# A change to a kernel

A Trainium2 kernel in Tile. Each change is traced through the code before it is run; then its result is given, and at the end why.

## The inputs

From the reference program:

~~~python
D_MODEL = 1024
BATCH = 1
SEQ = 2048
DEPTH = 1
DEC_BATCH = 8
DEC_SEQ = 1
PAST_LEN = 16384
PAGE_SIZE = 128
N_META = 16
POOL_WIDTH = D_MODEL // 2
POOL_WINDOWS = (2, 4, 8, 16)
POOL_GROUPS = len(POOL_WINDOWS)
POOL_GROUP_IN = POOL_WIDTH // POOL_GROUPS
POOL_GROUP_OUT = D_MODEL // POOL_GROUPS
POOL_HIST = max(POOL_WINDOWS) - 1
SSM_WIDTH = D_MODEL // 2
SSM_GROUP_CH = 16
SSM_GROUPS = SSM_WIDTH // SSM_GROUP_CH
SSM_STATE = 64
D_FF = 2816
CONV_W = 3
RMS_EPS = 1e-6
DT_MIN = 1e-3
DT_MAX = 1e-1
IN_COLS = POOL_WIDTH + SSM_WIDTH + 2 * D_MODEL
kernel_name = "hybrid_pool_s5_convffn_decode_step"
_first_inputs = setup_inputs
_narrow_inputs = setup_inputs
~~~

The reference program's inputs, by name, type and shape:

~~~text
x_prompt: float32 [1, 2048, 1024]
x_sample: float32 [8, 1, 1024]
state_pool: float32 [1, 8, 15, 512]
state_ssm_re: float32 [1, 8, 32, 64]
state_ssm_im: float32 [1, 8, 32, 64]
state_conv: float32 [1, 8, 2, 2816]
meta_tokens: float32 [16, 1024]
norm1_g: float32 [1, 1024]
w_in: float32 [1, 1024, 3072]
pool_w: float32 [1, 4, 128, 256]
pool_scale: float32 [1, 1024]
ssm_A_re: float32 [1, 32, 64]
ssm_A_im: float32 [1, 32, 64]
ssm_log_dt: float32 [1, 32]
ssm_B_re: float32 [1, 32, 64, 16]
ssm_B_im: float32 [1, 32, 64, 16]
ssm_C_re: float32 [1, 32, 16, 64]
ssm_C_im: float32 [1, 32, 16, 64]
ssm_D: float32 [1, 512]
w_glu: float32 [1, 512, 2048]
w_out: float32 [1, 1024, 1024]
norm2_g: float32 [1, 1024]
w_up: float32 [1, 1024, 5632]
conv_w: float32 [1, 3, 2816]
conv_b: float32 [1, 2816]
w_down: float32 [1, 2816, 1024]
norm_f_g: float32 [1024]
~~~

## The kernel

This version passes the check below. Parts that the changes do not touch are left out, as marked.

~~~python
import math
from contextlib import ExitStack
import concourse.bass as bass
import concourse.tile as tile
from concourse import mybir
from concourse.masks import make_identity
from concourse._compat import with_exitstack
F32 = mybir.dt.float32
F32R = mybir.dt.float32r
BF16 = mybir.dt.bfloat16
I32 = mybir.dt.int32
AF = mybir.ActivationFunctionType
ALU = mybir.AluOpType
MUL, ADD, SUB, MAX = ALU.mult, ALU.add, ALU.subtract, ALU.max
PSUM = bass.MemoryType.PSUM
DRAM = bass.MemoryType.DRAM
P = 128
D = 1024
KT = 8
DFF = 2816
NF = 22
NMETA = 16
NS = 8
EPS = 1e-6
G = 32
TC = 8
NCH = 258
UC = 16 + NCH
YC = 8 + NCH
MAGIC = 12582912.0
PIECES = [(0, 280), (280, 664), (664, 1048), (1048, 1432), (1432, 1816), (1816, 2072)]
PARTS = [(0, 1), (2, 3, 4, 5)]
SKIP = 14
NG = 2072 - SKIP
GP_PIECES = [(0, 266), (266, 650), (650, 1034), (1034, 1418), (1418, 1802), (1802, 2058)]
# ... lines 36 to 41 stand in the diff
    return math.ldexp(round(math.ldexp(m, n)), e - n)
INV2PI = 0.15915494309189535
C1 = _bits(INV2PI, 12)
C2 = _bits(INV2PI - C1, 12)
C3 = INV2PI - C1 - C2
LN2H = _bits(math.log(2.0), 12)
LN2L = math.log(2.0) - LN2H
@with_exitstack
def hybrid_kernel(ctx, tc, x_prompt, x_sample, state_pool, state_re, state_im, state_conv, meta,
                  norm1_g, w_in, pool_w, pool_scale, A_re, A_im, log_dt, B_re, B_im, C_re, C_im,
                  ssm_D, w_glu, w_out, norm2_g, w_up, conv_w, conv_b, w_down, norm_f_g,
                  y_p, y_s, pool_p, re_p, im_p, conv_p, pool_s, re_s, im_s, conv_s,
                  dbg=None, stop=None):
    nc = tc.nc
    V, S, T, GP = nc.vector, nc.scalar, nc.tensor, nc.gpsimd
    dma, gdma = nc.sync.dma_start, nc.gpsimd.dma_start
# ... lines 58 to 60 left out
    w_in, w_glu, w_out, w_up, w_down = w_in[0], w_glu[0], w_out[0], w_up[0], w_down[0]
    pool_w = pool_w[0]
    def pool(name, bufs=1, space=None, side=None):
        kw = dict(name=name, bufs=bufs)
        if space is not None:
            kw["space"] = space
        if side is not None:
            kw["side"] = side
        if space is not DRAM:
            kw["reuse_waits"] = "tile"
        return tc.tile_pool(**kw)
    const = ctx.enter_context(pool("const"))
    wctx = ctx.enter_context(ExitStack())
    wpool = wctx.enter_context(pool("wpool", side="right"))
    psum = ctx.enter_context(pool("psum", space=PSUM))
    dram = ctx.enter_context(pool("dram", space=DRAM))
    def bank(tag, name):
        return psum.tile([P, 512], F32, tag=tag, name=name, bufs=4)
    U1 = dram.tile([512, TC, UC], F32, name="U1")
    Y1 = dram.tile([512, TC, YC], F32, name="Y1")
    UP = dram.tile([512, 16 + 2064], F32, name="UP")
    PD = dram.tile([D, NG], F32, name="PD")
    GS = dram.tile([D, NG], F32, name="GS")
    TZ = dram.tile([G, P, P], F32, name="TZ")
# ... lines 85 to 91 stand in the diff
    colv = const.tile([P, 112], F32, name="colv")
    c_scale, c_cb, c_cw = 16, 24, 46
    warm = const.tile([P, 1], F32, name="warm")
    S.activation(warm, ident[:, 0:1], AF.Square)
    def col(i):
        return colv[:, i:i + 1]
    def split(raw, hi, lo, eng=None):
        S.copy(hi, raw)
        return (eng or V).tensor_tensor(lo, raw, hi.bitcast(F32), op=SUB)
    def load_w(srcs, name):
        raw = wpool.tile([P, 1024], F32, tag="raw", name=f"raw_{name}", bufs=2)
        hi = wpool.tile([P, 1024], F32R, tag="whi", name=f"whi_{name}", bufs=3)
        lo = wpool.tile([P, 1024], F32R, tag="wlo", name=f"wlo_{name}", bufs=3)
        n = 0
        for a, k, src in srcs:
            c = src.shape[-1]
            dst = raw[:, 0:k * (1024 // k)].rearrange("p (k c) -> p k c", k=k)[:, :, a:a + c]
            dma(dst, src)
        split(raw, hi, lo)
        return hi, lo
    def mm3(ps, wh, wl, xh, xl, start, stop):
        T.matmul(ps, wh, xh, start=start, stop=False)
        T.matmul(ps, wh, xl, start=False, stop=False)
        T.matmul(ps, wl, xh, start=False, stop=stop)
    def rest_parts(x, src, r):
        S.copy(x[:, :, 0:r], src)
        V.tensor_tensor(x[:, :, 32:32 + r], src, x[:, :, 0:r].bitcast(F32), op=SUB)
    def rest_products(ps, x, wh, wl, start, stop):
        if not stop:
            T.matmul(ps[0:64, :], x, wh, start=start, stop=False)
        T.matmul(ps[0:32, :], x[:, 0:32], wl, start=False, stop=False)
        if stop:
            T.matmul(ps[0:64, :], x, wh, start=False, stop=True)
    def rest_add(pl, x, ps, r, name):
        t = pl.tile([32, 512], F32, tag="rest", name=f"rest_{name}", bufs=1)[0:r]
        S.copy(t, ps[32:32 + r, :])
        V.tensor_tensor(x, ps[0:r, :], x, op=ADD)
        V.tensor_tensor(x, t, x, op=ADD)
    def rsqrt(pl, out, ss, n, name):
        v = pl.tile([P, 8], F32, tag="rs_v", name=f"rv_{name}", bufs=2)[:, :n]
        h = pl.tile([P, 8], F32, tag="rs_h", name=f"rh_{name}", bufs=2)[:, :n]
        t = pl.tile([P, 8], F32, tag="rs_t", name=f"rt_{name}", bufs=2)[:, :n]
        iy = pl.tile([P, 8], I32, tag="rs_i", name=f"ri_{name}", bufs=2)[:, :n]
        V.tensor_scalar(v, ss, 1.0 / D, EPS, op0=MUL, op1=ADD)
        V.tensor_scalar(h, v, -0.5, None, op0=MUL)
        V.tensor_scalar(iy, v.bitcast(I32), 1, None, op0=ALU.logical_shift_right)
# ... lines 138 to 143 left out
    def transpose_split(src, m, hi, lo, off, name):
        for q in range(2):
            ps = bank("B", f"ptr_{name}_{q}")
            v = ps.rearrange("p (k c) -> p k c", k=4)
            for k in range(4):
                kt = 4 * q + k
                T.transpose(v[:, k, 0:m], src[0:m, kt * P:(kt + 1) * P], ident[0:m, 0:m])
            dst = hi[:, 4 * q:4 * q + 4, off:off + m]
            S.copy(dst, v[:, :, 0:m])
            V.tensor_tensor(lo[:, 4 * q:4 * q + 4, off:off + m], v[:, :, 0:m], dst.bitcast(F32), op=SUB)
    gsc = ctx.enter_context(ExitStack())
    h1pool = gsc.enter_context(pool("h1pool"))
    evac = gsc.enter_context(pool("evac"))
    h0ctx = ExitStack()
    h0pool = h0ctx.enter_context(pool("h0pool"))
    hT = []
    for j, (a, b) in enumerate(PIECES):
        hp = h0pool if j in PARTS[0] else h1pool
        hT.append((hp.tile([P, KT, b - a], F32R, name=f"hTh{j}"), hp.tile([P, KT, b - a], F32R, name=f"hTl{j}")))
    usp = evac.tile([P, 4, NS], F32, name="usp")
    ssum = evac.tile([P, 4, NS], F32, name="ssum")
    psamp = evac.tile([16, 512], F32, name="psamp")
    xctx = ExitStack()
    xpool = xctx.enter_context(pool("xpool", side="right"))
    g1B = xpool.tile([P, D], F32, name="g1B")
    def norm_piece(j):
        a, b = PIECES[j]
        tiles = []
        off = 0
        if j == 0:
            tiles.append((0, 24, None))
            off = 24
        while off < b - a:
            tiles.append((off, P, a + off - 24))
            off += P
        ss = xpool.tile([P, 4], F32, tag="ss", name=f"ss_{j}", bufs=2)
        rs = xpool.tile([P, 4], F32, tag="rs", name=f"rs_{j}", bufs=2)
        xs = []
        if j == 0:
            V.memset(ss[:, 0:1], 1.0)
        for i, (o, m, p0) in enumerate(tiles):
            xt = xpool.tile([P, D], F32, tag="xt", name=f"xt_{j}_{i}", bufs=4)
            if p0 is None:
# ... lines 187 to 189 left out
            else:
                dma(xt, x_prompt[p0:p0 + P, :])
            junk = xpool.tile([P, D], BF16, tag="junk", name=f"junk_{j}_{i}", bufs=1)
            S.activation(junk[0:m], xt[0:m], AF.Square, accum_out=ss[0:m, i:i + 1])
            xs.append(xt)
        if j == 0:
            dma(g1B, norm1_g[0].partition_broadcast(P))
        rsqrt(xpool, rs[:, 0:len(tiles)], ss[:, 0:len(tiles)], len(tiles), f"n1_{j}")
        for i, (o, m, p0) in enumerate(tiles):
# ... lines 199 to 203 left out
    def proj(ps, w, j, skip=0):
        hi, lo = w
        xh, xl = hT[j]
# ... lines 207 to 212 left out
    def u_ssm(m, j, w):
# ... lines 214 to 228 left out
        else:
            nch = n // TC
            c0 = 16 + (a - 8) // TC
# ... lines 232 to 234 left out
    def u_pool(m, j, w):
# ... lines 236 to 240 left out
        rows = UP[m * P:(m + 1) * P, :]
# ... lines 242 to 262 left out
    vrow = xpool.tile([P, P], F32, tag="sr", name="vrow", bufs=2)
# ... lines 264 to 281 left out
    for r0 in range(0, 352, P):
        n = min(P, 352 - r0)
        sr = xpool.tile([P, P], F32, tag="sr", name=f"sr_{r0}", bufs=2)
# ... lines 285 to 308 left out
    def pool_d(g, j):
# ... lines 310 to 317 left out
        while step < w:
            nxt = gpool.tile([P, 400], F32, tag=f"s{step % 3}", name=f"s_{g}_{j}_{step}", bufs=1)
            lo = 2 * step - 1
# ... lines 321 to 335 left out
    def gate_pool(g, part):
        pr = gpool.tile([P, 256], F32, tag="pwr", name=f"pwr_{g}_{part}", bufs=1)
        ph = gpool.tile([P, 256], F32R, tag="pwh", name=f"pwh_{g}_{part}", bufs=2)
        pl = gpool.tile([P, 256], F32R, tag="pwl", name=f"pwl_{g}_{part}", bufs=2)
# ... lines 340 to 342 left out
        for j in PARTS[part]:
# ... lines 344 to 346 left out
            for i in range(2):
# ... lines 348 to 355 left out
                c0 = a + skip - SKIP
                nc.scalar.dma_start(PD[m * P:(m + 1) * P, c0:c0 + n], sg[:, 0:n])
                yield
    def gate_ssm(m, part):
        w = w_in_tile(16 + m, f"gs{part}_{m}")
        for j in PARTS[part]:
# ... lines 362 to 368 left out
            c0 = a + skip - SKIP
# ... lines 370 to 384 left out
    def ssm_setup():
# ... lines 386 to 395 left out
        for i, dst in enumerate((lr, li)):
# ... lines 397 to 415 left out
        dt, th, mg = t32("dt"), t32("th"), t32("mg")
        exp(dt, ld)
        V.tensor_tensor(th, li, dt, op=MUL)
        V.tensor_tensor(er, lr, dt, op=MUL)
# ... lines 420 to 422 left out
        R = tp.tile([P, G, 9], F32, name="R")
# ... lines 424 to 430 left out
        tl, A, s, ph, pl = t32("tl"), t32("A"), t32("s"), t32("ph"), t32("pl")
        V.tensor_copy(thr, th)
        tH = thr.bitcast(F32)
        V.tensor_tensor(tl, th, tH, op=SUB)
# ... lines 435 to 438 left out
        V.tensor_scalar(A, tH, C1, None, op0=MUL)
        frac(A, er)
        V.tensor_scalar(s, th, C3, None, op0=MUL)
        V.scalar_tensor_tensor(s, tl, C2, s, op0=MUL, op1=ADD)
        V.scalar_tensor_tensor(s, tH, C2, s, op0=MUL, op1=ADD)
        V.scalar_tensor_tensor(s, tl, C1, s, op0=MUL, op1=ADD)
        V.tensor_scalar(ph, A, 768.0, None, op0=ADD)
        V.tensor_scalar(ph, ph, 768.0, None, op0=SUB)
        V.tensor_tensor(A, A, ph, op=SUB)
        V.tensor_tensor(pl, A, s, op=ADD)
        ph8, pl8 = t32("ph8"), t32("pl8")
        V.tensor_scalar(ph8, ph, 8.0, None, op0=MUL)
        frac(ph8, er)
        V.tensor_scalar(pl8, pl, 8.0, None, op0=MUL)
# ... lines 453 to 489 left out
        V.tensor_tensor(den, lr, lr, op=MUL)
        V.tensor_tensor(t, li, li, op=MUL)
        V.tensor_tensor(den, den, t, op=ADD)
        V.reciprocal(den, den)
        V.tensor_scalar(nr, ar, 1.0, None, op0=SUB)
        V.tensor_tensor(qr, nr, lr, op=MUL)
        V.tensor_tensor(t, ai, li, op=MUL)
        V.tensor_tensor(qr, qr, t, op=ADD)
        V.tensor_tensor(qr, qr, den, op=MUL)
        V.tensor_tensor(qi, ai, lr, op=MUL)
        V.tensor_tensor(t, nr, li, op=MUL)
        V.tensor_tensor(qi, qi, t, op=SUB)
        V.tensor_tensor(qi, qi, den, op=MUL)
# ... lines 503 to 509 left out
        V.tensor_tensor(cr, cr, ct, op=SUB)
        V.tensor_tensor(ci, Y[:, :, 1:9], qrb, op=MUL)
        V.tensor_tensor(ct, X[:, :, 1:9], qib, op=MUL)
        V.tensor_tensor(ci, ci, ct, op=ADD)
# ... lines 514 to 523 left out
        for c in range(2):
            rows = slice(c * P, (c + 1) * P)
# ... lines 526 to 541 left out
        V.tensor_tensor(AH, AH, hs, op=ADD)
# ... lines 543 to 550 left out
        for _ in gate_ssm(m, 0):
            pass
    for g in range(4):
        for _ in gate_pool(g, 0):
# ... lines 555 to 557 left out
    BA = wk.tile([P, G, 16], F32, name="BA")
# ... lines 559 to 561 left out
    for dst, src in ((BA, B_re), (BB, B_im)):
        for i in range(2):
            dma(dst[i * 64:(i + 1) * 64], src[0].rearrange("g n p -> n g p"))
    for dst, src in ((CA, C_re), (CB, C_im)):
# ... lines 566 to 573 left out
    def wt(g, shape, tag, bufs=1):
        return wk.tile(shape, F32, tag=tag, name=f"{tag}_{g}", bufs=bufs)
# ... lines 576 to 579 left out
        GP.tensor_tensor(dst, dst, t, op=op)
# ... lines 581 to 619 left out
        V.tensor_tensor(cosT, c1, c2, op=MUL)
        V.tensor_tensor(tt, s1, s2, op=MUL)
        V.tensor_tensor(cosT, cosT, tt, op=SUB)
        tu = wt(g, [P, 17, 16], "tu")
        GP.tensor_tensor(sinT, s1, c2, op=MUL)
        GP.tensor_tensor(tu, c1, s2, op=MUL)
        GP.tensor_tensor(sinT, sinT, tu, op=ADD)
        h.update(u=u, tp=tp_, kc=kc, co=cosT.rearrange("p a b -> p (a b)")[:, 0:NCH], si=sinT.rearrange("p a b -> p (a b)")[:, 0:NCH])
    def ssm_states(g):
        h = held[g]
        u, co, si = h["u"], h.pop("co"), h.pop("si")
# ... lines 631 to 639 left out
        V.tensor_tensor(ga, pc, co, op=MUL)
        turned(gb, pc)
        V.tensor_tensor(ga, ga, gb, op=SUB)
# ... lines 643 to 653 left out
        py = bank("B", f"pyo_{g}")
# ... lines 655 to 687 left out
    for c in range(2):
        rows = slice(c * P, (c + 1) * P)
# ... lines 690 to 710 left out
    def z_piece(j):
# ... lines 712 to 715 left out
        c0 = 10 + (a + o - 10) // TC
# ... lines 717 to 736 left out
    def glu(i, w, js):
        wh, wl = w
        for j in js:
# ... lines 740 to 756 left out
            GP.tensor_tensor(m[:, 0:n], m[:, 0:n], gt[:, 0:n], op=MUL)
# ... lines 758 to 760 left out
    for i, _ in enumerate(units):
# ... lines 762 to 766 left out
    wo = octx.enter_context(pool("wo"))
    zs = zctx.enter_context(pool("zs", side="right"))
    zy = zctx.enter_context(pool("zy2", side="right"))
    wo_ = [[wo.tile([P, KT, 512], F32R, name=f"wo{n}0") for n in "hl"]]
    wo.tile([P, 64], F32, name="wo_gap")
    wo_.append([wo.tile([P, KT, 512], F32R, name=f"wo{n}1") for n in "hl"])
    def w_out_tile(i):
        raw = zs.tile([P, D], F32, tag="raw", name=f"wor_{i}", bufs=2)
        dma(raw, w_out[i * P:(i + 1) * P, :])
        for h in range(2):
            split(raw[:, 512 * h:512 * (h + 1)], wo_[h][0][:, i, :], wo_[h][1][:, i, :])
# ... lines 778 to 783 left out
    for i in range(2, KT):
        glu(i, glu_w(i), range(6))
        w_out_tile(i - 2)
    for i in range(6, KT):
# ... lines 788 to 791 left out
    upA = fctx.enter_context(pool("upA", side="right"))
    bctx = ExitStack()
    bpool = bctx.enter_context(pool("bpool", side="right"))
    nctx = ExitStack()
    ost = nctx.enter_context(pool("ost", side="right"))
    osc = nctx.enter_context(pool("osc", side="right"))
    pctx = ExitStack()
    osm = pctx.enter_context(pool("osm", side="right"))
    MGv = [t.rearrange("(k p) c -> p k c", p=P) for t in MG]
    H2v = H2.rearrange("(k p) c -> p k c", p=P)
    g2B = osc.tile([P, D], F32, name="g2B")
    begun, last_add = [], [None]
    me = osm.tile([P, KT, 64], F32R, name="me")
    V.memset(me.bitcast(F32), 0.0)
    def later(dst, src):
        with tc.issue_after(begun[0]):
            return dma(dst, src)
    def out_products(j):
        a, b = GP_PIECES[j]
        tiles = col_tiles(j)
        ss = osc.tile([P, 4], F32, tag="ss", name=f"oss_{j}", bufs=2)
        rs = osc.tile([P, 4], F32, tag="rs", name=f"ors_{j}", bufs=2)
        if j == 0:
            V.memset(ss[:, 0:1], 1.0)
        x2 = []
        for t, (o, r, p0) in enumerate(tiles):
            mt = osm.tile([P, KT, P], F32, tag="mt", name=f"mt_{j}_{t}", bufs=4)
            m = mt[:, :, 0:r]
            if p0 is None:
                begun.append(dma(m, MGv[j][:, :, o:o + r]).ins)
            else:
                later(m, MGv[j][:, :, o:o + r])
            if p0 is None:
                rest_parts(me, m, r)
            else:
                mh = osm.tile([P, KT, P], F32R, tag="mh", name=f"mh_{j}_{t}", bufs=2)
                ml = osm.tile([P, KT, P], F32R, tag="ml", name=f"ml_{j}_{t}", bufs=2)
                split(m, mh, ml)
            xt = osc.tile([P, D], F32, tag="x2", name=f"x2_{j}_{t}", bufs=4)
            if p0 is None:
                later(xt[0:8], x_sample)
                later(xt[8:10], meta[14:16, :])
            else:
                later(xt, x_prompt[p0:p0 + P, :])
            x2.append(xt)
            acc = [bank("A", f"po_{j}_{t}_{h}") for h in range(2)]
            if p0 is None:
                for h in range(2):
                    for k in range(KT):
                        rest_products(acc[h], me[:, k, :], wo_[h][0][:, k, :], wo_[h][1][:, k, :], k == 0, k == KT - 1)
                    rest_add(ost, xt[0:r, h * 512:(h + 1) * 512], acc[h], r, f"o{h}")
            else:
                for h in range(2):
                    for k in range(KT):
                        wH, wL = wo_[h][0][:, k, :], wo_[h][1][:, k, :]
                        T.matmul(acc[h], mh[:, k, :], wH, start=k == 0, stop=False)
                        T.matmul(acc[h], mh[:, k, :], wL, start=False, stop=False)
                        T.matmul(acc[h], ml[:, k, :], wH, start=False, stop=k == KT - 1)
                    c = slice(h * 512, (h + 1) * 512)
                    last_add[0] = V.tensor_tensor(xt[:, c], acc[h], xt[:, c], op=ADD)
            dma(X2D[a + o:a + o + r, :], xt[0:r])
            jk = osc.tile([P, D], BF16, tag="junk", name=f"ojk_{j}_{t}", bufs=1)
            S.activation(jk[0:r], xt[0:r], AF.Square, accum_out=ss[0:r, t:t + 1])
        return ss, rs, x2
    def out_norm(j, ss, rs, x2):
        a = GP_PIECES[j][0]
        tiles = col_tiles(j)
        if j == 0:
# ... lines 860 to 866 stand in the diff
            V.scalar_tensor_tensor(xs[0:r], x2[t][0:r], rs[0:r, t:t + 1], g2B[0:r], op0=MUL, op1=MUL)
            ht = ost.tile([P, KT, P], F32, tag="ht", name=f"ht_{j}_{t}", bufs=2)
            for q in range(2):
                ps = bank("B", f"pn2_{j}_{t}_{q}")
                v = ps.rearrange("p (k c) -> p k c", k=4)
# ... lines 872 to 880 stand in the diff
            return bpool.tile([P, 4, NH], F32, tag="B", name=f"{name}_{s}", bufs=5)
        b11, b21, b12, b22, t = bt("b11"), bt("b21"), bt("b12"), bt("b22"), bt("bt")
        for dst, k0, c in ((b11, 0, c0), (b12, 0, c0 + NH), (b22, 4, c0 + NH), (b21, 4, c0)):
            dma(dst, H2v[:, k0:k0 + 4, c:c + NH])
        ops = {}
        made = []
        def sp(key, src):
            i = SLOTS[(7 * s + len(ops)) % 8]
            x = (xe if i == 7 else xc).tile([P, 2, 4, NH], F32R, tag=f"x{i}", name=f"x{key}_{s}", bufs=1)
            split(src, x[:, 0], x[:, 1], GP if s == 0 and key in (2, 5) else V)
            ops[key] = (x[:, 0], x[:, 1])
        GP.tensor_tensor(t, b12, b11, op=SUB)
        GP.tensor_tensor(b12, b22, b12, op=SUB)
        def make(key):
            if key in ops:
                return ops[key]
            if key == 6:
                made.append(V.tensor_tensor(b11, b22, t, op=SUB))
            if key == 4:
                GP.tensor_tensor(b11, b21, b11, op=SUB)
            sp(key, {1: b11, 6: b11, 7: b12, 5: t, 3: b22, 4: b11, 2: b21}[key])
            return ops[key]
        make.made = made
        return make
    def w_ops(s, f):
        r1 = upA.tile([P, KT, P], F32, tag="r", name=f"wr1_{s}_{f}", bufs=4)
        r2 = upA.tile([P, KT, P], F32, tag="r", name=f"wr2_{s}_{f}", bufs=4)
        later(r1, w_up[:, f * P:(f + 1) * P].rearrange("(k p) c -> p k c", p=P))
        later(r2, w_up[:, DFF + f * P:DFF + (f + 1) * P].rearrange("(k p) c -> p k c", p=P))
        ops = {}
        def sp(key, src):
            hi = fw.tile([P, 4, P], F32R, tag="wh", name=f"wh{key}_{s}_{f}", bufs=9)
            lo = fw.tile([P, 4, P], F32R, tag="wl", name=f"wl{key}_{s}_{f}", bufs=9)
            split(src, hi, lo)
            ops[key] = (hi, lo)
        def st(name):
            return upA.tile([P, 4, P], F32, tag=name, name=f"w{name}_{s}_{f}", bufs=2)
        a11, a12, a21, a22 = r1[:, 0:4, :], r1[:, 4:8, :], r2[:, 0:4, :], r2[:, 4:8, :]
        s2, s3, s4 = st("S2"), st("S3"), st("S4")
        GP.tensor_tensor(s3, a11, a21, op=SUB)
        s1 = a21
        GP.tensor_tensor(s1, a21, a22, op=ADD)
        GP.tensor_tensor(s2, s1, a11, op=SUB)
        GP.tensor_tensor(s4, a12, s2, op=SUB)
        srcs = {1: a11, 6: s2, 7: s3, 5: s1, 3: s4, 4: a22, 2: a12}
        def make(key):
            if key not in ops:
                sp(key, srcs[key])
            return ops[key]
        return make
    def ft(tag, name, bufs=1):
        return fs.tile([P, NH], F32, tag=tag, name=name, bufs=bufs)
    def up(s, f, X, W):
        n = 2 * NH
        nm = f"{s}_{f}"
        pr = {}
        for key in ORDER:
            p_ = psum.tile([P, 512], F32, tag="AB"[key % 2], name=f"pu{key}_{nm}", bufs=4)
            for k in range(4):
                mm3(p_[:, 0:NH], W[key][0][:, k, :], W[key][1][:, k, :], X[key][0][:, k, :], X[key][1][:, k, :], k == 0, k == 3)
            pr[key] = p_[:, 0:NH]
        g = fs.tile([P, n + 2], F32, tag="g", name=f"g_{nm}", bufs=2)
        v = fs.tile([P, n], F32, tag="v", name=f"v_{nm}", bufs=2)
        off = 0 if s == 0 else 2
        if s:
            GP.tensor_copy(g[:, 0:2], hist[:, :, f])
        s1, s16, t, s5 = ft("s1", f"s1_{nm}"), ft("s16", f"s16_{nm}"), ft("t", f"t_{nm}"), ft("s5", f"s5_{nm}")
        S.copy(s1, pr[1])
        V.tensor_tensor(g[:, off:off + NH], pr[2], s1, op=ADD)
        V.tensor_tensor(s16, pr[6], s1, op=ADD)
        S.copy(s5, pr[5])
        V.tensor_tensor(s1, pr[5], s16, op=ADD)
        V.tensor_tensor(g[:, off + NH:off + n], pr[3], s1, op=ADD)
# ... lines 954 to 997 stand in the diff
    out_norm(4, *out_products(4))
    rest = out_products(5)
    octx.close()
    lctx = ExitStack()
    xc = lctx.enter_context(pool("xc"))
    with tc.high_priority(offset=120):
        for key in ORDER[:3]:
            mk(key)
    tc.add_manual_dep(last_add[0].ins, mk.made[0].ins.name,
                      mybir.DependencyInfo(mybir.DependencyClass.NoSync, mybir.DependencyReason.DATA),
                      reason="the next phase's first operands do not wait behind the last sum")
    pctx.close()
    fw = lctx.enter_context(pool("fw"))
    with tc.high_priority(offset=120):
        for key in ORDER[:3]:
            mw(key)
        mk(ORDER[3])
        mw(ORDER[3])
    out_norm(5, *rest)
# ... lines 1017 to 1022 stand in the diff
        X = {}
        for f in range(NF):
            if s or f:
                mw = w_ops(s, f)
            W = {}
            for key in ORDER:
                if f == 0:
                    X[key] = mk(key)
                W[key] = mw(key)
            if s == NSB - 1 and f == 0:
# ... lines 1033 to 1041 stand in the diff
        T.transpose(pq[0:88, 0:P], gsamp[:, 4 * q:4 * q + 4, :].rearrange("p b f -> p (b f)"), ident)
        so = ft("s1", f"so_{q}")
        V.tensor_copy(so[0:88, 0:P], pq[0:88, 0:P])
        for i in range(4):
            dma(conv_s[0, 4 * q + i, 1, :].rearrange("(f p) -> f p", p=P), so[i * NF:(i + 1) * NF, 0:P])
    pq = bank("B", "pgp")
    T.transpose(pq[0:44, 0:P], hist.rearrange("p k f -> p (k f)"), ident)
    so = ft("s1", "sop")
    V.tensor_copy(so[0:44, 0:P], pq[0:44, 0:P])
    dma(conv_p[0, 0].rearrange("k (f p) -> (k f) p", p=P), so[0:44, 0:P])
# ... lines 1052 to 1060 stand in the diff
        V.tensor_tensor(s0, s0, s1, op=ADD)
        rsqrt(ds_, rs[:, 0:n], s0, n, f"nf_{name}")
        for j, (x, r, dst) in enumerate(tiles):
            if scaled and j % 2:
                S.activation(x[0:r], x[0:r], AF.Copy, scale=rs[0:r, j:j + 1])
            elif scaled:
# ... lines 1067 to 1156 stand in the diff
        'norm1_g', 'w_in', 'pool_w', 'pool_scale', 'ssm_A_re', 'ssm_A_im', 'ssm_log_dt', 'ssm_B_re', 'ssm_B_im',
        'ssm_C_re', 'ssm_C_im', 'ssm_D', 'w_glu', 'w_out', 'norm2_g', 'w_up', 'conv_w', 'conv_b', 'w_down', 'norm_f_g']
_OUTS = [(1, 2048, 1024), (8, 1, 1024), (1, 1, 15, 512), (1, 1, 32, 64), (1, 1, 32, 64), (1, 1, 2, 2816),
         (1, 8, 15, 512), (1, 8, 32, 64), (1, 8, 32, 64), (1, 8, 2, 2816)]
def kernel(**inputs):
    import numpy as _np
    import concourse.bacc as _bacc
    import concourse.tile as _tile
    from concourse import mybir as _mybir
    from concourse.bass_utils import run_bass_kernel_spmd as _run
    nc = _bacc.Bacc("TRN2", target_bir_lowering=False, num_devices=1)
    arrays, args = {}, []
    for name in _INS:
        a = _np.ascontiguousarray(inputs[name])
        arrays[f"in_{name}_dram"] = a
        args.append(nc.dram_tensor(f"in_{name}_dram", a.shape, _mybir.dt.from_np(a.dtype), kind="ExternalInput").ap())
    for i, shape in enumerate(_OUTS):
        args.append(nc.dram_tensor(f"out_{i}_dram", shape, F32, kind="ExternalOutput").ap())
# ... lines 1175 to 1178 left out
~~~

## The check

Each version is built for the chip and then run in the instruction-level simulator with its race detector on. The run must end, and the outputs must be finite and agree with the reference within bounds. A version can fail by a data race, a semaphore race, a deadlock, NaN or inf, wrong values, a read of memory that it has not written, or a refusal by the build. The simulator fills memory that was never written with NaN and refuses most reads of bytes that still belong to an earlier tile. Tile gives a tile its slot at its first write; tiles of one tag take their slots in the order in which the code first writes them, while other ready work may be reordered; a deadlock over slots is found when the kernel is built.

## Change 1, to the kernel above

~~~diff
--- before.py
+++ after.py
@@ -36,6 +36,7 @@
 NH = 344
 NSB = 3
 NU = 2 * NH * NSB
+NT = 1024
 WIN = (2, 4, 8, 16)
 def _bits(x, n):
     m, e = math.frexp(x)
@@ -85,7 +86,7 @@
     MG = [dram.tile([D, b - a], F32, name=f"MG{j}") for j, (a, b) in enumerate(GP_PIECES)]
     X2D = dram.tile([NG, D], F32, name="X2D")
     H2 = dram.tile([D, NU], F32, name="H2")
-    AT = dram.tile([DFF, NU], F32, name="AT")
+    SD = [dram.tile([DFF // 2, n, NT], F32, name=f"SD{i}") for i, n in enumerate((2, 2, 3))]
     ident = const.tile([P, P], F32, name="ident")
     make_identity(nc, ident)
     stT = const.tile([P, NS, 2, NF], F32, name="stT")
@@ -860,7 +861,7 @@
             later(g2B, norm2_g[0].partition_broadcast(P))
             zpad = ost.tile([P, KT, NU - NG], F32, name="zpad")
             GP.memset(zpad, 0.0)
-            gdma(H2v[:, :, NG:NU], zpad)
+            gdma(H2v[:, :, 0:NU - NG], zpad)
         rsqrt(osc, rs[:, 0:len(tiles)], ss[:, 0:len(tiles)], len(tiles), f"n2_{j}")
         for t, (o, r, p0) in enumerate(tiles):
             xs = ost.tile([P, D], F32, tag="xs", name=f"xs_{j}_{t}", bufs=1)
@@ -872,9 +873,17 @@
                 for k in range(4):
                     T.transpose(v[:, k, 0:r], xs[0:r, (4 * q + k) * P:(4 * q + k + 1) * P], ident[0:r, 0:r])
                 S.copy(ht[:, 4 * q:4 * q + 4, 0:r], v[:, :, 0:r])
-            dma(H2v[:, :, a + o:a + o + r], ht[:, :, 0:r])
+            if p0 is None:
+                parts = ((0, NS, NH), (NS, r, 6))
+            else:
+                m = min(max(336 - p0, 0), r)
+                parts = ((0, m, p0 + 8), (m, r, p0 + m + 16))
+            for i0, i1, c in parts:
+                if i1 > i0:
+                    dma(H2v[:, :, c:c + i1 - i0], ht[:, :, i0:i1])
     hist = upA.tile([P, 2, NF], F32, name="hist")
     gsamp = upA.tile([P, NS, NF], F32, name="gsamp")
+    asamp = upA.tile([P, NF, NS], F32, name="asamp")
     def b_tiles(s):
         c0 = 2 * NH * s
         def bt(name):
@@ -954,44 +963,83 @@
         V.tensor_tensor(t, pr[7], s16, op=ADD)
         GP.tensor_tensor(v[:, NH:n], t, s5, op=ADD)
         V.tensor_tensor(v[:, 0:NH], pr[4], t, op=ADD)
-        if s < NSB - 1:
-            GP.tensor_copy(hist[:, :, f], g[:, off + n - 2:off + n])
+        GP.tensor_copy(hist[:, :, f], g[:, off + n - 2:off + n])
+        c = fs.tile([P, n], F32, tag="c", name=f"c_{nm}", bufs=2)
+        if s == 0:
+            S.copy(gsamp[:, :, f], g[:, NH:NH + 8])
+            GP.tensor_copy(g[:, NH + 6:NH + 8], g[:, NH - 2:NH])
+            def at(i):
+                return bass.AP(tensor=g.tensor, offset=g.offset + 6 + i, ap=[list(g.ap[0]), [NH, 2], [1, NH - 8]])
+            cv = c.rearrange("p (h c) -> p h c", h=2)[:, :, 8:]
         else:
-            GP.tensor_copy(hist[:, :, f], g[:, off + n - 8:off + n - 6])
-        o = 10 if s == 0 else 0
-        m = n - o
-        h0 = 8 if s == 0 else 0
-        c = fs.tile([P, n], F32, tag="c", name=f"c_{nm}", bufs=2)
-        S.activation(c[:, o:n], g[:, h0:h0 + m], AF.Identity, scale=col(c_cw + f), bias=col(c_cb + f))
-        V.scalar_tensor_tensor(c[:, o:n], g[:, h0 + 1:h0 + 1 + m], col(c_cw + NF + f), c[:, o:n], op0=MUL, op1=ADD)
-        V.scalar_tensor_tensor(c[:, o:n], g[:, h0 + 2:h0 + 2 + m], col(c_cw + 2 * NF + f), c[:, o:n], op0=MUL, op1=ADD)
+            def at(i):
+                return g[:, i:i + n]
+            cv = c
+        S.activation(cv, at(0), AF.Identity, scale=col(c_cw + f), bias=col(c_cb + f))
+        V.scalar_tensor_tensor(cv, at(1), col(c_cw + NF + f), cv, op0=MUL, op1=ADD)
+        V.scalar_tensor_tensor(cv, at(2), col(c_cw + 2 * NF + f), cv, op0=MUL, op1=ADD)
         if s == 0:
-            V.tensor_copy(gsamp[:, :, f], g[:, 0:8])
-            V.tensor_scalar(c[:, 0:8], stT[:, :, 0, f], col(c_cw + f), col(c_cb + f), op0=MUL, op1=ADD)
-            V.scalar_tensor_tensor(c[:, 0:8], stT[:, :, 1, f], col(c_cw + NF + f), c[:, 0:8], op0=MUL, op1=ADD)
-            V.scalar_tensor_tensor(c[:, 0:8], g[:, 0:8], col(c_cw + 2 * NF + f), c[:, 0:8], op0=MUL, op1=ADD)
-            V.memset(c[:, 8:10], 0.0)
+            cs = c[:, NH:NH + 8]
+            V.tensor_scalar(cs, stT[:, :, 0, f], col(c_cw + f), col(c_cb + f), op0=MUL, op1=ADD)
+            V.scalar_tensor_tensor(cs, stT[:, :, 1, f], col(c_cw + NF + f), cs, op0=MUL, op1=ADD)
+            V.scalar_tensor_tensor(cs, gsamp[:, :, f], col(c_cw + 2 * NF + f), cs, op0=MUL, op1=ADD)
+            V.memset(c[:, 0:8], 0.0)
         S.activation(c, c, AF.Gelu_apprx_tanh)
         GP.tensor_tensor(c, c, v, op=MUL)
-        GP.dma_start(AT[f * P:(f + 1) * P, 2 * NH * s:2 * NH * (s + 1)], c)
+        if s == 0:
+            GP.tensor_copy(asamp[:, f, :], c[:, NH:NH + 8])
+        inner.append(c)
+        if f % 2 == 0:
+            return
+        ce, co = inner
+        inner.clear()
+        o = 8 if s == 0 else 0
+        w = NH - o
+        q0 = s * NH - 8 if s else 0
+        rows = slice(f // 2 * P, (f // 2 + 1) * P)
+        def put(i, x):
+            GP.dma_start(SD[i][rows, :, q0:q0 + w], x[:, :, o:])
+        ce, co = [x.rearrange("p (h c) -> p h c", h=2) for x in (ce, co)]
+        e = fe.tile([P, 3, NH], F32, tag="e", name=f"e_{nm}", bufs=1)
+        put(1, co)
+        V.tensor_tensor(e[:, 0], ce[:, 1], co[:, 1], op=ADD)
+        V.tensor_tensor(e[:, 1], e[:, 0], ce[:, 0], op=SUB)
+        V.tensor_tensor(ce[:, 1], ce[:, 0], ce[:, 1], op=SUB)
+        V.tensor_tensor(e[:, 2], co[:, 0], e[:, 1], op=SUB)
+        put(0, ce)
+        put(2, e)
+    inner = []
     ORDER = (1, 2, 6, 5, 3, 7, 4)
     SLOTS = (0, 1, 2, 6, 3, 4, 5, 7)
     def sname(pl, tag, name):
         return pl.tile([P, 4, P], F32, tag=tag, name=name, bufs=2).rearrange("p a b -> p (a b)").bitcast(F32R)
-    def dw_tile(f, h, name):
-        raw = upA.tile([P, KT, P], F32, tag="r", name=f"dwr_{name}", bufs=4).rearrange("p (k a) b -> p k (a b)", k=2)
-        hi = dpre.tile([P, 2, 512], F32R, tag="hi", name=f"dwh_{name}", bufs=3)
-        lo = dpre.tile([P, 2, 512], F32R, tag="lo", name=f"dwl_{name}", bufs=3)
-        ins = dma(raw, w_down[f * P:(f + 2) * P, h * 512:(h + 1) * 512].rearrange("(k p) c -> p k c", p=P))
-        split(raw, hi, lo)
+    DPROD = {1: ((0, 0), ((0, 0),)), 2: ((1, 0), ((1, 0),)), 6: ((2, 1), ((1, 1), (0, 1), (0, 0))), 5: ((2, 0), ((0, 1), (0, 0))),
+             3: ((2, 2), ((1, 1),)), 7: ((0, 1), ((1, 1), (0, 1))), 4: ((1, 1), ((1, 1), (0, 1), (0, 0), (1, 0)))}
+    SIGNS = {6: (SUB, ADD), 5: (SUB,), 7: (SUB,), 4: (SUB, ADD, SUB)}
+    def t_tile(key, kp, hi, lo, pl=None):
+        raws = []
+        for n, (kr, h) in enumerate(DPROD[key][1]):
+            raw = (pl or dt).tile([P, 4, P] if pl else [P, 512], F32, tag="S3" if pl else "tr", name=f"tr_{key}_{kp}_{n}", bufs=2 if pl else 6)
+            if pl:
+                raw = raw.rearrange("p a b -> p (a b)")
+            f = 2 * kp + kr
+            dma(raw, w_down[f * P:(f + 1) * P, h * 512:(h + 1) * 512])
+            raws.append(raw)
+        for n, op in enumerate(SIGNS.get(key, ())):
+            GP.tensor_tensor(raws[0], raws[0], raws[n + 1], op=op)
+        split(raws[0], hi, lo)
+        return hi, lo
+    def s_tile(key, h, k0):
+        i, part = DPROD[key][0]
+        nm = f"{key}_{h}_{k0}"
+        m = min(2, NF // 2 - k0)
+        raw = upA.tile([P, KT, P], F32, tag="r", name=f"sr_{nm}", bufs=4).rearrange("p (k a) b -> p k (a b)", k=2)[:, 0:m]
+        hi = dpre.tile([P, 2, 512], F32R, tag="hi", name=f"sh_{nm}", bufs=3)[:, 0:m]
+        lo = dpre.tile([P, 2, 512], F32R, tag="lo", name=f"sl_{nm}", bufs=3)[:, 0:m]
+        ins = dma(raw, SD[i][k0 * P:(k0 + m) * P, part, h * 512:(h + 1) * 512].rearrange("(k p) c -> p k c", p=P)).ins
+        for k in range(m):
+            split(raw[:, k], hi[:, k], lo[:, k])
         return hi, lo, ins
-    def a_tiles(b, f, dst):
-        c0 = 10 + 512 * b
-        raw = upA.tile([P, KT, P], F32, tag="r", name=f"ar_{b}_{f}", bufs=4).rearrange("p (k a) b -> p k (a b)", k=2)
-        dma(raw, AT[f * P:(f + 2) * P, c0:c0 + 512].rearrange("(k p) c -> p k c", p=P))
-        for k in range(2):
-            split(raw[:, k, :], *dst[k])
-        return dst
     for j in range(4):
         out_norm(j, *out_products(j))
     mk, mw = b_tiles(0), w_ops(0, 0)
@@ -1017,6 +1065,7 @@
     nctx.close()
     fs = lctx.enter_context(pool("fs"))
     xe = lctx.enter_context(pool("xe"))
+    fe = lctx.enter_context(pool("fe"))
     for s in range(NSB):
         if s:
             mk = b_tiles(s)
@@ -1033,9 +1082,9 @@
                 bctx.close()
                 dpre = fctx.enter_context(pool("dpre", side="right"))
             if s == NSB - 1 and f == NF - 1:
-                w_first = dw_tile(0, 0, "0_0_0")
-                first = (sname(upA, "S2", "ah_0_0"), sname(upA, "S3", "al_0_0")), (sname(upA, "S4", "ah_0_1"), dpre.tile([P, 512], F32R, name="al_0_1"))
-                a_first = a_tiles(0, 0, first)
+                s_first = s_tile(1, 0, 0)
+                t_first = [t_tile(1, 0, sname(upA, "S2", "th_0"), sname(upA, "S4", "tl_0"), upA),
+                           t_tile(1, 1, sname(upA, "S2", "th_1"), sname(upA, "S4", "tl_1"), upA)]
             up(s, f, X, W)
     for q in range(2):
         pq = bank("B", f"pgs_{q}")
@@ -1052,9 +1101,32 @@
     lctx.close()
     dctx = ExitStack()
     ds_ = dctx.enter_context(pool("ds"))
-    da = dctx.enter_context(pool("da"))
+    dt = dctx.enter_context(pool("dt"))
     gfB = ds_.tile([P, D], F32, name="gfB")
-    dma(gfB, norm_f_g.partition_broadcast(P))
+    x1 = [ds_.tile([P, D], F32, name=f"x1_{q}") for q in range(8)]
+    x2 = [ds_.tile([P, D], F32, name=f"x2_{q}") for q in range(8)]
+    L, R = slice(0, 512), slice(512, D)
+    ss = [[[ds_.tile([P, 5], F32, name=f"dss_{r}_{h}_{c}") for c in range(2)] for h in range(2)] for r in range(2)]
+    for r in range(2):
+        for h in range(2):
+            for c in range(2):
+                V.memset(ss[r][h][c], 1.0)
+    def token_parts(r, q):
+        out = []
+        starts = (0, 336, 680, NT)
+        first = ((0, 672, 1360), (336, 1016, 1704))[r]
+        for s in range(NSB):
+            a, b = max(q * P, starts[s]), min((q + 1) * P, starts[s + 1])
+            if a < b:
+                out.append((a - q * P, b - q * P, first[s] + a - starts[s]))
+        return out
+    def residual(dst, r, q, c):
+        for a, b, p in token_parts(r, q):
+            dma(dst[a:b], X2D[10 + p:10 + p + b - a, c])
+    def half_sum(x, s):
+        jk = ds_.tile([P, 512], BF16, tag="junk", name="djk", bufs=1)
+        r = x.shape[0]
+        S.activation(jk[0:r], x, AF.Square, accum_out=s)
     def last_norm(tiles, s0, s1, name, scaled=False):
         n = len(tiles)
         rs = ds_.tile([P, 5], F32, tag="rs", name=f"drs_{name}", bufs=2)
@@ -1067,90 +1139,125 @@
                 V.tensor_scalar(x[0:r], x[0:r], rs[0:r, j:j + 1], None, op0=MUL)
             else:
                 V.scalar_tensor_tensor(x[0:r], x[0:r], rs[0:r, j:j + 1], gfB[0:r], op0=MUL, op1=MUL)
-            dma(dst, x[0:r])
-    def down(b, rest):
-        extra = None
-        c0 = 10 + 512 * b
-        last = b == 3
-        x2, x2_rows = [], []
-        at = []
-        for j in range(4):
-            x2.append(ds_.tile([P, D], F32, tag="x2", name=f"dx2_{b}_{j}", bufs=6))
-            x2_rows.append((X2D[c0 + P * j:c0 + P * (j + 1), :]))
-        tiles = [(x2[j], P, y_p[0, 512 * b + P * j:512 * b + P * (j + 1), :]) for j in range(4)]
-        if b == 1:
-            xe, se = rest
-            tiles.append((xe, NS, y_s.rearrange("b o d -> (b o) d")))
-        ss = [ds_.tile([P, 5], F32, tag=f"ss{h}", name=f"dss_{b}_{h}", bufs=2) for h in range(2)]
-        def half_sum(j, h, r):
-            jk = ds_.tile([P, 512], BF16, tag="junk", name=f"djk_{b}_{j}_{h}", bufs=1)
-            S.activation(jk[0:r], tiles[j][0][0:r, 512 * h:512 * (h + 1)], AF.Square, accum_out=ss[h][0:r, j:j + 1])
-        def add(j, h, acc):
-            c = slice(h * 512, (h + 1) * 512)
-            V.tensor_tensor(x2[j][:, c], acc, x2[j][:, c], op=ADD)
-            half_sum(j, h, P)
-        def products(acc, j, i, w, k2):
-            xh, xl = at[i][0][:, j * P:(j + 1) * P], at[i][1][:, j * P:(j + 1) * P]
-            T.matmul(acc, xh, w[0][:, k2, :], start=i == 0, stop=False)
-            T.matmul(acc, xh, w[1][:, k2, :], start=False, stop=False)
-            T.matmul(acc, xl, w[0][:, k2, :], start=False, stop=i == NF - 1)
+            for a, b, d in dst:
+                dma(d, x[a:b])
+    def outputs(r, q):
+        return [(a, b, y_p[0, p:p + b - a, :]) for a, b, p in token_parts(r, q)]
+    xs = ds_.tile([NS, D], F32, name="xsamp")
+    se = ds_.tile([P, NF, 64], F32R, name="se")
+    def samples_add(ae, cols, name):
+        t = ds_.tile([32, 512], F32, tag="rest", name=f"rest_{name}", bufs=1)[0:NS]
+        S.copy(t, ae[32:32 + NS, :])
+        V.tensor_tensor(t, ae[0:NS, :], t, op=ADD)
+        for c in cols:
+            V.tensor_tensor(xs[:, c], t, xs[:, c], op=ADD)
+    SAMPLES = {1: (0, (L, R)), 2: (1, (L,)), 5: (0, (R,)), 3: (1, (R,))}
+    DORDER = (1, 2, 6, 5, 3, 7, 4)
+    NP = NF // 2
+    tops = {}
+    def t_make(key, kp):
+        if (key, kp) not in tops:
+            tops[key, kp] = t_tile(key, kp, *[dt.tile([P, 512], F32R, tag=f"t{n}", name=f"t{n}_{key}_{kp}", bufs=13) for n in "hl"])
+    def finish(key, h, j, acc):
+        q = 4 * h + j
+        a, b = x1[q], x2[q]
+        if key == 1:
+            S.copy(b[:, L], acc)
+            V.tensor_tensor(a[:, L], acc, a[:, L], op=ADD)
+        elif key == 2:
+            V.tensor_tensor(a[:, L], acc, a[:, L], op=ADD)
+            half_sum(a[:, L], ss[0][h][0][:, j:j + 1])
+        elif key == 6:
+            V.tensor_tensor(b[:, L], acc, b[:, L], op=ADD)
+            GP.tensor_tensor(a[:, R], a[:, R], b[:, L], op=ADD)
+        elif key == 5:
+            V.tensor_tensor(a[:, R], acc, a[:, R], op=ADD)
+            V.tensor_tensor(b[:, R], acc, b[:, R], op=ADD)
+        elif key == 3:
+            V.tensor_tensor(a[:, R], acc, a[:, R], op=ADD)
+            half_sum(a[:, R], ss[0][h][1][:, j:j + 1])
+        elif key == 7:
+            V.tensor_tensor(b[:, L], acc, b[:, L], op=ADD)
+            GP.tensor_tensor(b[:, R], b[:, R], b[:, L], op=ADD)
+            half_sum(b[:, R], ss[1][h][1][:, j:j + 1])
+            xr = ds_.tile([P, 512], F32, tag="xr", name=f"xr_{q}", bufs=2)
+            residual(xr, 1, q, L)
+            GP.tensor_tensor(b[:, L], b[:, L], xr, op=ADD)
+            if h == 1:
+                GP.tensor_tensor(b[:, R], b[:, R], gfB[:, R], op=MUL)
+        else:
+            V.tensor_tensor(b[:, L], b[:, L], acc, op=SUB)
+            half_sum(b[:, L], ss[1][h][0][:, j:j + 1])
+            if h == 1:
+                GP.tensor_tensor(b[:, L], b[:, L], gfB[:, L], op=MUL)
+    for k in range(2):
+        tops[1, k] = t_first[k]
+    for n, key in enumerate(DORDER):
         for h in range(2):
-            V.memset(ss[h], 1.0)
-            acc = [bank("AB"[h], f"pd_{b}_{h}_{j}") for j in range(4)]
-            ws = []
-            for f in range(0, NF, 2):
-                begun = (b, h, f) == (0, 0, 0)
-                w = w_first if begun else dw_tile(f, h, f"{b}_{h}_{f}")
-                if begun:
-                    at += a_first
-                elif h == 0:
-                    at += a_tiles(b, f, [[da.tile([P, 512], F32R, tag=f"a{n}", name=f"a{n}_{b}_{f + k}", bufs=24) for n in "hl"] for k in range(2)])
-                if last and h == 1 and f >= NF - 4:
-                    ws.append((f, w))
-                    continue
-                for k2 in range(2):
-                    for j in range(4):
-                        products(acc[j], j, f + k2, w, k2)
-                if h == 0 and f == 8:
-                    with tc.issue_after(w[2].ins):
+            acc = [bank("AB"[h], f"pd_{key}_{h}_{j}") for j in range(4)]
+            last = (key, h) == (DORDER[-1], 1)
+            ae = bank("B", f"pde_{key}") if h == 0 and key in SAMPLES else None
+            ops = []
+            for k0 in range(0, NP, 2):
+                ks = range(k0, min(k0 + 2, NP))
+                if h == 0:
+                    for k in ks:
+                        t_make(key, k)
+                elif n + 1 < len(DORDER) and k0 % 4 == 0:
+                    t_make(DORDER[n + 1], k0 // 2)
+                    t_make(DORDER[n + 1], k0 // 2 + 1)
+                sh, sl, ins = s_first if (key, h, k0) == (1, 0, 0) else s_tile(key, h, k0)
+                for k in ks:
+                    ops.append((k, sh[:, k - k0], sl[:, k - k0]))
+                def products(j, k, xh, xl):
+                    c = slice(j * P, (j + 1) * P)
+                    th, tl = tops[key, k]
+                    T.matmul(acc[j], xh[:, c], th, start=k == 0, stop=False)
+                    T.matmul(acc[j], xh[:, c], tl, start=False, stop=False)
+                    T.matmul(acc[j], xl[:, c], th, start=False, stop=k == NP - 1)
+                if not (last and k0 >= NP - 3):
+                    for o in ops:
                         for j in range(4):
-                            dma(x2[j], x2_rows[j])
-                if b == 0 and h == 1 and f == 8:
-                    xe = ds_.tile([NS, D], F32, name="xe")
-                    sr = ds_.tile([P, NF, NS], F32, name="sraw")
-                    se = ds_.tile([P, NF, 64], F32R, name="se")
-                    with tc.issue_after(w[2].ins):
-                        dma(xe, X2D[0:NS, :])
-                        dma(sr, AT[:, 0:NS].rearrange("(f p) c -> p f c", p=P))
-                    V.memset(se.bitcast(F32), 0.0)
-                    rest_parts(se, sr, NS)
-                    extra = (xe, se)
-                if b == 1:
-                    if f == 0:
-                        ae = bank("BA"[h], f"pde_{h}")
-                    for k2 in range(2):
-                        rest_products(ae, se[:, f + k2, :], w[0][:, k2, :], w[1][:, k2, :], f + k2 == 0, f + k2 == NF - 1)
+                            products(j, *o)
+                        if ae is not None:
+                            f = 2 * o[0] + SAMPLES[key][0]
+                            rest_products(ae, se[:, f, :], *tops[key, o[0]], o[0] == 0, o[0] == NP - 1)
+                    ops = []
+                if (key, h) == (1, 0):
+                    if k0 == 0:
+                        V.memset(se.bitcast(F32), 0.0)
+                        rest_parts(se, asamp, NS)
+                    with tc.issue_after(ins):
+                        if k0 in (4, 6):
+                            for q in range(2 * k0 - 8, 2 * k0 - 4):
+                                residual(x1[q], 0, q, slice(0, D))
+                        if k0 == 6:
+                            dma(xs, X2D[0:NS, :])
+                        if k0 == 8:
+                            dma(gfB, norm_f_g.partition_broadcast(P))
+                if (key, h) == (2, 0) and k0 in (4, 6, 8, 10):
+                    with tc.issue_after(ins):
+                        for q in range(k0 - 4, k0 - 2):
+                            residual(x2[q][:, R], 1, q, R)
             for j in range(4):
-                for f, w in ws:
-                    for k2 in range(2):
-                        products(acc[j], j, f + k2, w, k2)
-                add(j, h, acc[j])
-                if last:
-                    c = slice(h * 512, (h + 1) * 512)
-                    GP.tensor_tensor(x2[j][:, c], x2[j][:, c], gfB[:, c], op=MUL)
-            if last and h == 1:
-                for j in (0, 2):
-                    last_norm(tiles[j:j + 2], ss[0][:, j:j + 2], ss[1][:, j:j + 2], f"{b}_{j}", scaled=True)
-            if b == 1:
-                rest_add(ds_, xe[:, h * 512:(h + 1) * 512], ae, NS, f"d{h}")
-                half_sum(4, h, NS)
-        if not last:
-            n = len(tiles)
-            last_norm(tiles, ss[0][:, 0:n], ss[1][:, 0:n], f"{b}")
-        return extra
-    rest = None
-    for b in range(4):
-        rest = down(b, rest)
+                for o in ops:
+                    products(j, *o)
+                finish(key, h, j, acc[j])
+            if ae is not None:
+                samples_add(ae, SAMPLES[key][1], f"{key}")
+            if key == 3:
+                tiles = [(x1[4 * h + j], P, outputs(0, 4 * h + j)) for j in range(4)]
+                if h == 0:
+                    for c, cols in enumerate((L, R)):
+                        half_sum(xs[:, cols], ss[0][0][c][0:NS, 4:5])
+                    tiles.append((xs, NS, [(0, NS, y_s.rearrange("b o d -> (b o) d"))]))
+                m = len(tiles)
+                last_norm(tiles, ss[0][h][0][:, 0:m], ss[0][h][1][:, 0:m], f"0_{h}")
+            if key == 4:
+                tiles = [(x2[4 * h + j], P, outputs(1, 4 * h + j)) for j in range(4)]
+                for j in range(0, 4, 4 - 2 * h):
+                    e = slice(j, j + 4 - 2 * h)
+                    last_norm(tiles[e], ss[1][h][0][:, e], ss[1][h][1][:, e], f"1_{h}_{j}", scaled=h == 1)
     dctx.close()
     fctx.close()
 _INS = ['x_prompt', 'x_sample', 'state_pool', 'state_ssm_re', 'state_ssm_im', 'state_conv', 'meta_tokens',
~~~

### Trace

1. Hunks in order.
 - NT=1024 is new.
 - DRAM `AT` becomes three tensors `SD[0..2]` of [1408, 2/2/3, 1024].
 - `zpad` goes to H2 columns 0:6, and `out_norm` scatters rows by `parts`.
 - upA gains `asamp`.
 - `up` gets a new conv layout, and the c tiles are paired through `inner`, `e` and three stores.
 - `dw_tile`/`a_tiles` become `t_tile`/`s_tile`.
 - Pool `fe` and new first tiles are added.
 - The down phase is rewritten as seven products, with pools ds and dt.

2. Are all 2064 H2 columns written once? The rest tile (r=10) sends rows 0:8 to 344:352 and rows 8:10 to 6:8. p0=0 goes to 8:136. p0=256 has m=80: 264:344, then rows 80:128 from 352. p0=384 has m=0 and starts at 400. The last, p0=1920, starts at 1936 and ends at 2064. With zpad at 0:6 there is no gap or overlap. `b_tiles(0)` reads 0:688 after pieces 0 to 3 are traced, so its columns already have their writers.

3. Conv at s=0. g holds columns 0:688. `S.copy(gsamp[:, :, f], g[:, NH:NH + 8])` saves the samples before GP overwrites 350:352 with 342:344. `at(0)` starts at 6 and at 350, each for 336 elements; outputs are c 8:344 and 352:688. Output 8 uses 6, 7, 8 (meta, meta, prompt 0). Output 352 uses 350, 351, 352, which are prompts 334, 335, 336. `at(2)` ends at 688 of 690. Dim 0 is g's own partition step, so the operand is legal.

4. Are c's leftovers filled? c 344:352 comes from stT and gsamp, c 0:8 from the memset, so the Gelu reads no unwritten bytes. v 0:688 is whole. For s=1, `off`=2 and g[0:2]=hist, whose values are prompts 670 and 671, while the block starts at 672. At s=2 hist ends as prompts 2046 and 2047, what `conv_p` needs.

5. Pair block. f=0 appends and returns; f=1 unpacks and clears. c has bufs=2: c_2's first write waits until c_0 or c_1 is released, and the last readers of both (V operations, `put(1, co)` and `put(0, ce)`) are all traced at f=1. e with one slot waits for the previous pair's `put(2, e)`. No cycle arises. The `asamp` copy precedes the overwrite of `ce[:, 1]`.

6. Algebra of the left operands: e0=A21+A22, e1=e0-A11, ce1=A11-A21, e2=A12-e1. `put(1, co)` stores A12 and A22. Extents: s=0 gives q 0:336 (o=8), s=1 336:680, s=2 680:1024. Rows are f//2*128, with f=21 ending at 1408. Every SD byte that is read is written.

7. Right operands. Key 6: B22-B12+B11. Key 5: B12-B11. Key 7: B22-B12. Key 4: B22-B12+B11-B21. DPROD picks part S2 for 6, S1 for 5, S4 for 3, S3 for 7 and A22 for 4, a consistent Winograd set.

8. `finish`. x1 L = residual+P1+P2. x2 L = P1, then +P6, +P7, +residual, -P4. x1 R = residual+(P1+P6)+P5+P3. x2 R = residual+P5+(P1+P6+P7). All four match C11, C21, C12, C22. Each VectorE operation has at most one PSUM input; GP operands are all SBUF. `half_sum` precedes the gfB multiply, and only h=1 uses `scaled`.

9. Residual rows and outputs. For q=2, r=0: rows 0:80 are prompts 256:336 and rows 80:128 start at 672, matching SD columns 256:384. X2D adds 10, which agrees with the ten rest rows. x1 loads: k0=4 gives q 0:4, k0=6 gives 4:8, before finish of key 1. x2 R loads: (2,0), k0=4,6,8,10 give q pairs 0 to 7, before key 5. x2 L is first written by `S.copy(b[:, L], acc)`.

10. Samples. Key 1 gives E·B11 to L and R, key 2 O·B21 to L, key 5 E·(B12-B11) to R, key 3 O·B22 to R. The sums are right. `samples_add` for key 3 comes before `half_sum(xs...)`. se is zeroed and filled at k0=0.

11. Could the 13-slot t ring deadlock? Key 1 writes 9 (k=2..10), then key 2 k=0..5 during h=1. The 14th (k=4, traced at k0=8) needs (1,2), last read at h=1, k0=2. In steady state, key n+1's k=2, traced at k0=4, needs key n's k=0, last read at k0=0. k=4 needs k=2, read at k0=2, traced before k0=8. Every release is earlier in program order. tr: key 4 takes four of six slots; the next tile's waits fall on the previous tile's combines and split, already traced.

12. Last pass (key 4, h=1): k0=8 and 10 are deferred, holding two of three hi/lo slots. `ops` keeps k=8,9,10 and each j finishes in turn with stop at k=10. k0=10 has m=1. PSUM: pde takes a B slot after the previous h=1 accumulators; the fourth B bank of the next half waits for `samples_add`, traced before.

13. First tiles. `s_tile(1, 0, 0)` reads SD[0] rows 0:256, columns 0:512, stored by s=0 and s=1. `t_tile(..., upA)` uses S3 raws and S2/S4 operands; the old S tiles were consumed by `mw`. `dt` is not evaluated when pl is given.

14. Space in bytes, FFN phase.
 - upA: 16384+12288+192+704+704=30272.
 - bpool 27520, xc 77056, xe 11008, fw 36864.
 - fs: 5568+5504+5504+5504=22080.
 - fe 4128, const about 2400.
 - Sum 211328 of about 212,800, tight but inside.

 Before `nctx.close()`: 2400+77056+36864+30272+27520+14528+22912=211552, inside. Down phase: ds 87104, dt 65536, upA 30272, dpre 24576, const 2400, together 209888, inside. Const tiles in omitted lines could shift this; none is visible.

15. PSUM reads by ScalarE and VectorE of one bank in `finish` key 1: the Trainium skill's PSUM page names two readers on a bank and quadrant as a collision. These go through tracked tile accesses on one bank tile, which are ordered.

16. Weighing. No fault was found in columns, signs, rings or slots. The riskiest new access is the hand-built `bass.AP(tensor=g.tensor, ...)`, closed by its offset 6+i, step NH and count 336 staying inside g. The remaining doubts are a thin SBUF margin of about 1.2 KiB and added rounding from a second Winograd stage, kept small by the hi/lo splits. The forecast is that it passes.

Verdict before the run: it passes the check (chance of passing: 83 in 100).

### Result

The version read memory that it had not written, or went out of bounds.

~~~text
RuntimeError: Attempt to read data for sbuf tensor se_22280 (id: 3473) accessed memory that's potentially conflicting with
  - x1_2_18724 (line 898, id: 2850)
~~~

## Trying a fix

The message names a read of `se` touching bytes still held by `x1_2`. Line 898 is the `.tile` call in `sp` of `b_tiles`, so this is product 1's operand for s=2 in the earlier phase, not the residual tile also named `x1_2`. For `(key, h) == (1, 0)` and `k0 == 0`, the new loop traces `rest_products` on `se[:, 0, :]` and `se[:, 2, :]` first. The `V.memset` and `rest_parts` that first write `se` stand below, under `if k0 == 0:`, so nothing makes those reads wait. Step 10 missed the order inside the pass. A repair must write all of `se` before the loops; its source `asamp` is complete after s=0. The loads of `x1`, `x2`, `xs` and `gfB` precede their uses.

~~~diff
--- before.py
+++ after.py
@@ -1146,4 +1146,6 @@
     xs = ds_.tile([NS, D], F32, name="xsamp")
     se = ds_.tile([P, NF, 64], F32R, name="se")
+    V.memset(se.bitcast(F32), 0.0)
+    rest_parts(se, asamp, NS)
     def samples_add(ae, cols, name):
         t = ds_.tile([32, 512], F32, tag="rest", name=f"rest_{name}", bufs=1)[0:NS]
@@ -1225,7 +1227,4 @@
                     ops = []
                 if (key, h) == (1, 0):
-                    if k0 == 0:
-                        V.memset(se.bitcast(F32), 0.0)
-                        rest_parts(se, asamp, NS)
                     with tc.issue_after(ins):
                         if k0 in (4, 6):
~~~

The memset covers all 22 by 64 columns of `se`, and `rest_parts` fills 0:8 and 32:40, before any matmul is traced, so every read has its writer. No tile or byte is added. The first write of `se` waits only for tiles whose last uses are already traced, so no cycle over slots appears. What remains is a later fault that this read hid, in the seven products or in their rounding; the sums and loads recount correctly, so a pass is likely. Chance of passing: 87 in 100.

The patched version passed the check.

The pass confirms that `se` needed its fill traced before its readers, and that no second failure was hidden behind that read in this check; the patched version was not run on a chip. Moving `V.memset` and `rest_parts` above the loops cures the fault. It gives up nothing of the change: all seven products stay. Writing `se` before the loops is one repair, not the only one as the text before the run has it: the same two lines, placed in trip `k0 == 0` of `(1, 0)` above the loop over `ops`, would also stand before every read.

## Why change 1 failed

Dependencies follow the written order: a read does not wait for a write traced after it, and the check states that most reads of bytes that still belong to an earlier tile are refused. Before the change, the fill stood at `b == 0` and `rest_products` at `b == 1`, in the next block. On a chip (not run), stale operands would enter the k = 0 and k = 1 terms of key 1, and so both halves of `xs` and `y_s`.

The trace in hindsight. Step 10 went wrong. It closed with "se is zeroed and filled at k0=0", which names the right trip but not the place inside it, and it assumed that a fill in the same trip comes before the use. For k0 = 0, `ops` holds k = 0 and 1, so two slices of `se` are read unwritten. Running that one trip line by line would have shown it.

Step 16 then called "rings" and signs clean and ranked the hand-built `bass.AP` as the riskiest access, passing over the rewritten fill and use of `se`. The patched version keeps that access and passes. The SBUF margin of about 1.2 KiB is right for the phases that step 14 sums. It is about 212,800 less 211552, about 1,250 bytes, the sum before `nctx.close()`, while the FFN sum of 211328 leaves about 1,500. Steps 6 to 8, on the algebra, and step 11, on the 13-slot ring, hold.

To carry over. When a rewritten loop both fills a tile and uses it, walk the first trip line by line and check that the fill is written above the first read, not merely in the same trip.
